# A change to a kernel

A Trainium2 kernel in Tile for eight cores. Each change is traced through the code before it is run; then its result is given, and at the end why.

## The inputs

From the reference program:

~~~python
D_MODEL = 1024
BATCH = 1
SEQ = 1024
DEPTH = 1
MEM_LEN = 256
N_MLSTM_HEADS = 4
MLSTM_HEAD_DIM = 128
MLSTM_WIDTH = N_MLSTM_HEADS * MLSTM_HEAD_DIM
CONV_WIDTH = 4
MLSTM_CHUNK = 128
N_DIFF_HEADS = 4
DIFF_QK_DIM = 64
DIFF_V_DIM = 2 * DIFF_QK_DIM
DIFF_WIDTH = N_DIFF_HEADS * DIFF_V_DIM
Q_BLOCK = 128
N_MEM_HEADS = 4
MEM_HEAD_DIM = 128
MEM_WIDTH = N_MEM_HEADS * MEM_HEAD_DIM
MIX_WIDTH = MLSTM_WIDTH + DIFF_WIDTH + MEM_WIDTH
IN_WIDTHS = (MLSTM_WIDTH, MLSTM_WIDTH, MLSTM_WIDTH,
             2 * N_DIFF_HEADS * DIFF_QK_DIM, 2 * N_DIFF_HEADS * DIFF_QK_DIM, DIFF_WIDTH, DIFF_WIDTH,
             MEM_WIDTH, MEM_WIDTH)
IN_WIDTH = 4608
NORM_EPS = 1e-6
kernel_name = 'hybrid_mlstm_diffattn_memxattn'
_first_inputs = setup_float32
_narrow_inputs = setup_float32
~~~

The reference program's inputs, by name, type and shape, before any split over the cores:

~~~text
x: bfloat16 [1, 1024, 1024]
mem: bfloat16 [1, 256, 1024]
norm_g: bfloat16 [1, 1024]
w_in: bfloat16 [1, 1024, 4608]
conv_w: bfloat16 [1, 4, 512]
conv_b: bfloat16 [1, 512]
wq_m: bfloat16 [1, 4, 128, 128]
wk_m: bfloat16 [1, 4, 128, 128]
wv_m: bfloat16 [1, 4, 128, 128]
w_if: bfloat16 [1, 1536, 8]
b_if: bfloat16 [1, 8]
mnorm_g: bfloat16 [1, 512]
skip_m: bfloat16 [1, 512]
lam_q1: bfloat16 [1, 64]
lam_k1: bfloat16 [1, 64]
lam_q2: bfloat16 [1, 64]
lam_k2: bfloat16 [1, 64]
dnorm_g: bfloat16 [1, 512]
mem_norm_g: bfloat16 [1, 1024]
w_mem_kv: bfloat16 [1, 1024, 1024]
w_out: bfloat16 [1, 1536, 1024]
final_g: bfloat16 [1024]
~~~

## The kernel

This version passes the check below. Parts that the changes do not touch are left out, as marked.

~~~python
from collections import deque
from concourse import mybir, bass
from concourse.libnrt import PhysicalAddress, get_dma_mask_from_physical, logical_to_physical_core_id
from concourse.masks import make_identity
BF = mybir.dt.bfloat16
F32 = mybir.dt.float32
ALU = mybir.AluOpType
ACTF = mybir.ActivationFunctionType
AX = mybir.AxisListType
ENG = mybir.EngineType
GROUPS = [list(range(8))]
NEG = -1.0e30
EPS = 1e-6
HF = (slice(0, 512), slice(512, 1024))
def input_shard_spec():
    return {"x": (None, ("core_a", "core_b", "hbm"), None)}
def bc(ap, shape):
    return ap.to_broadcast(shape)
class Ctx:
    pass
class Banks:
    def __init__(self, nc, ps, wsb, hT, bufs):
        self.bufs = bufs
        self.nc, self.ps, self.wsb, self.hT, self.q = nc, ps, wsb, hT, deque()
    def bank(self, name, shape=(128, 512), dt=F32):
        return self.ps.tile(list(shape), dt, name=name, tag="b", bufs=self.bufs)
    def add(self, cost, fn):
        self.q.append((cost, fn))
    def fill(self, t):
        while self.q and t > 0:
            cost, fn = self.q.popleft()
            fn()
            t -= cost
    def projB(self, i, evac, name):
        for hf in range(2):
            box = []
            def step(k, hf=hf, box=box):
                if k == 0:
                    box.append(self.bank("%s%d" % (name, hf)))
                self.nc.tensor.matmul(box[0][:], self.wsb[:, i, k], self.hT[:, k, HF[hf]], start=(k == 0), stop=(k == 7))
            for k in range(8):
                self.add(0.263, lambda k=k, step=step: step(k))
            self.add(0, lambda hf=hf, box=box: evac(hf, box[0]))
    def projA(self, i, evac, name):
        for g in range(2):
            box = []
            def step(c, k, g=g, box=box):
                if not box:
                    box.append(self.bank("%s%d" % (name, g), (128, 4, 128)))
                t0 = (4 * g + c) * 128
                self.nc.tensor.matmul(box[0][:, c], self.hT[:, k, t0:t0 + 128], self.wsb[:, i, k],
                                      start=(k == 0), stop=(k == 7))
            for c in range(4):
                for k in range(8):
                    self.add(0.066, lambda c=c, k=k, step=step: step(c, k))
            self.add(0, lambda g=g, box=box: evac(g, box[0]))
    def silu2(self, i, th, z, name):
        def evac(h, p):
            self.nc.scalar.activation(out=th[:, HF[h]], in_=p[:], func=ACTF.Tanh, scale=0.5)
            self.nc.vector.scalar_tensor_tensor(out=z[:, HF[h]], in0=th[:, HF[h]], scalar=1.0, in1=p[:],
                                                op0=ALU.add, op1=ALU.mult)
        self.projB(i, evac, name)
def out_x(nc, g):
    g.po = [g.B.bank("po%d" % hf) for hf in range(2)]
    for hf in range(2):
        nc.tensor.matmul(g.po[hf][:], g.ident[:], g.xs[:, HF[hf]], start=True, stop=False)
def out_mm(nc, g, src, r0, w0):
    for r in range(4):
        for hf in range(2):
            nc.tensor.matmul(g.po[hf][:], src[:, r0 + r], g.w_out_sb[:, w0 + r, HF[hf]], start=False, stop=False)
def out_final(nc, g):
    po, fgb, junk, yo = g.po, g.fgb, g.junk, g.yo
    for hf in range(2):
        for r in range(4):
            nc.tensor.matmul(po[hf][:], g.ydall[:, 4 + r], g.w_out_sb[:, 4 + r, HF[hf]], start=False, stop=(r == 3))
    ss2, pf = g.ss2, g.pf
    nc.scalar.activation(out=junk[:, HF[0]], in_=po[0][:], func=ACTF.Square, accum_out=ss2[:, 0:1])
    nc.vector.tensor_tensor(out=pf[:, HF[0]], in0=po[0][:], in1=fgb[:, HF[0]], op=ALU.mult)
    nc.vector.tensor_scalar(ss2[:, 2:3], ss2[:, 0:1], 1.0 / 1024, EPS, ALU.mult, ALU.add)
    nc.scalar.activation(out=junk[:, HF[1]], in_=po[1][:], func=ACTF.Square, accum_out=ss2[:, 1:2])
    nc.scalar.activation(out=ss2[:, 3:4], in_=ss2[:, 1:2], func=ACTF.Sqrt, scale=1.0 / 1024, bias=ss2[:, 2:3])
    nc.vector.tensor_tensor(out=pf[:, HF[1]], in0=po[1][:], in1=fgb[:, HF[1]], op=ALU.mult)
    nc.vector.reciprocal(ss2[:, 4:5], ss2[:, 3:4])
    nc.scalar.activation(out=yo[:, HF[0]], in_=pf[:, HF[0]], func=ACTF.Copy, scale=ss2[:, 4:5])
    nc.vector.tensor_scalar(yo[:, HF[1]], pf[:, HF[1]], ss2[:, 4:5], None, ALU.mult)
def first_proj(nc, g, hook):
    cc, hT4, p0 = g.cc, g.hT4, g.p0
    for c in range(4):
        cc.wait_inc(cc.sems[c], g.inc, acquire=[hT4[:, 2 * c:2 * c + 2]])
    xp = [g.B.bank("p0_ps%d" % hf) for hf in range(2)]
    for k, hf in [(k, hf) for k in range(6) for hf in range(2)] + [(6, 0), (7, 0), (6, 1), (7, 1)]:
        if k == 6 and hf == 0:
            hook()
        nc.tensor.matmul(xp[hf][:], g.wsb[:, 0, k], g.hT[:, k, HF[hf]], start=(k == 0), stop=(k == 7))
    nc.scalar.copy(p0[:, 4:516], xp[0][:])
    nc.scalar.copy(p0[:, 516:1028], xp[1][:])
def mem_setup(nc, g):
    mss, mem, mn, memT, gT_, prmT, B, junk, ident = g.mss, g.mem, g.mn, g.memT, g.gT_, g.prmT, g.B, g.junk, g.ident
    for a in range(2):
        nc.scalar.activation(out=junk[:], in_=mem[:, a], func=ACTF.Square, accum_out=mss[:, a:a + 1])
    nc.vector.memset(g.wg[:], 0.0)
    nc.vector.memset(g.p0[:, 0:4], 0.0)
    nc.vector.tensor_scalar(g.brow[:], bc(g.identf[0:8, 7:8], [8, 512]), 0.5, None, ALU.mult)
    nc.vector.tensor_scalar(mss[:, 0:2], mss[:, 0:2], 1.0 / 1024, EPS, ALU.mult, ALU.add)
    nc.scalar.activation(out=mss[:, 2:4], in_=mss[:, 0:2], func=ACTF.Sqrt)
    nc.scalar.activation(out=g.warm[:, 0:1], in_=g.warm[:, 1:2], func=ACTF.Tanh)
    nc.vector.reciprocal(mss[:, 4:6], mss[:, 2:4])
# ... lines 108 to 125 left out
def kernel(tc, ins, outs):
# ... lines 127 to 129 left out
    SYNC_DEP = mybir.DependencyInfo(mybir.DependencyClass.Sync, mybir.DependencyReason.DATA)
    def rows(ap, k):
        return ap.rearrange("(k p) c -> p k c", p=128)
    g = Ctx()
    with tc.sbuf_pool(name="pool", bufs=1) as pool:
        def sb(shape, dt, name):
            return pool.tile(shape, dt, name=name)
# ... lines 137 to 150 left out
        def load_w(i):
            if i == 3:
                off = hcol + (1 - role) * 512 + 3072
            elif i == 4:
                off = hcol + 4096
            else:
                off = hcol + role * 1536 + 512 * i
            return nc.sync.dma_start(out=wsb[:, i], in_=rows(w_in[:, bass.ds(off, 128)], 8))
# ... lines 159 to 162 left out
        warm = sb([128, 2], F32, "warm")
        nc.vector.memset(warm[:], 1.0)
        nc.scalar.activation(out=warm[:, 0:1], in_=warm[:, 1:2], func=ACTF.Sqrt)
        ident = sb([128, 128], BF, "ident")
# ... lines 167 to 170 left out
        for r, n in ((4, "mnorm_g"), (5, "skip_m"), (6, "dnorm_g"), (7, "conv_b")):
            nc.gpsimd.dma_start(out=prm[r:r + 1, :], in_=ins[n][:, bass.ds(hcol, 128)])
        maskT = sb([128, 128], BF, "maskT")
        nc.vector.memset(maskT[:], 0.0)
        nc.gpsimd.affine_select(out=maskT[:], in_=maskT[:], compare_op=ALU.is_ge, fill=NEG, base=0,
                                pattern=[[1, 128]], channel_multiplier=-1)
        junk = sb([128, 1024], F32, "junk")
# ... lines 178 to 180 left out
        mine = sb([128, 8, 128], BF, "mine")
        hT = sb([128, 8, 1024], BF, "hT")
        hT4 = hT[:].rearrange("p k (r t) -> p k r t", t=128)
        prmT = sb([128, 8], F32, "prmT_sb")
        mss = sb([128, 6], F32, "mss")
        memT = sb([128, 8, 256], BF, "memT")
        mn = [sb([128, 1024], BF, "mn%d" % a) for a in range(2)]
        wT = sb([128, 3, 128], BF, "wT")
        wg = sb([128, 2, 16], BF, "wg")
        diagw = sb([128, 4, 128], BF, "diagw")
        brow = sb([8, 512], BF, "brow")
        mgh = sb([128, 2], F32, "mgh")
        p0 = sb([128, 1028], BF, "p0")
        recv = sb([128, 8, 16], F32, "recv")
        ycall = sb([128, 8, 128], BF, "ycall")
        half = (slice(0, 64), slice(64, 128))
        w_out_sb = sb([128, 12, 1024], BF, "w_out_sb")
        fgb = sb([128, 1024], BF, "fgb")
        yT = sb([128, 8, 128], BF, "yT")
        ymall = sb([128, 8, 128], BF, "ymall")
        ydall = sb([128, 8, 128], BF, "ydall")
        yc = sb([128, 4, 128], BF, "yc")
        zall = sb([128, 8, 128], BF, "zall")
        ym = sb([128, 4, 128], BF, "ym")
        yo = sb([128, 1024], BF, "yo")
        ss2 = sb([128, 6], F32, "ss2")
        pf = sb([128, 1024], F32, "pf")
        yy = sb([128, 8, 1024], BF, "yy")
        with tc.collective(replica_groups=GROUPS, shared_outs=[hT[:], recv[:], ycall[:], ymall[:], ydall[:], zall[:], yy[:]], sems=16) as cc:
            g.cc = cc
            with tc.psum_pool(name="ps", bufs=1) as ps, tc.manual_schedule(engines={ENG.PE, ENG.Activation, ENG.DVE}):
                B = Banks(nc, ps, wsb, hT, 6)
                nc.scalar.activation(out=junk[:, 0:512], in_=xs[:, 0:512], func=ACTF.Square, accum_out=ssa[:, 0:1])
                nc.vector.scalar_tensor_tensor(out=junk[:, 512:], in0=xs[:, 512:], scalar=1.0, in1=xs[:, 512:],
                                               op0=ALU.mult, op1=ALU.mult, accum_out=ssa[:, 1:2])
                nc.vector.tensor_scalar(ssa[:, 1:2], ssa[:, 1:2], 1.0 / 1024, EPS, ALU.mult, ALU.add)
                nc.scalar.activation(out=ssa[:, 2:3], in_=ssa[:, 0:1], func=ACTF.Sqrt, scale=1.0 / 1024, bias=ssa[:, 1:2])
                nc.vector.reciprocal(ssa[:, 3:4], ssa[:, 2:3])
                wps = B.bank("wps")
                def warm_pe(n, wps):
                    for _ in range(n):
                        nc.tensor.matmul(wps[:], ident[:], xs[:, 0:512], start=True, stop=True)
                for hf in range(2):
                    nc.vector.tensor_scalar(xn[:, HF[hf]], xs[:, HF[hf]], ssa[:, 3:4], None, ALU.mult)
                warm_pe(3, wps)
                pg_ps = B.bank("pg_ps", (128, 16), BF)
                nc.tensor.transpose(pg_ps[:], prg[:], ident[0:16, 0:16])
                nc.scalar.copy(gT_[:], pg_ps[:])
                xT = []
                for c in range(4):
                    p = B.bank("xT%d" % c, (128, 2, 128), BF)
                    for k in range(2):
                        nc.tensor.transpose(p[:, k], xn[:, (2 * c + k) * 128:(2 * c + k + 1) * 128], ident[:])
                    xT.append(p)
                warm_pe(5, wps)
                if True:
                    for c in range(4):
                        sl = slice(2 * c, 2 * c + 2)
                        nc.vector.tensor_tensor(out=mine[:, sl], in0=xT[c][:],
                                                in1=bc(gT_[:, sl].unsqueeze(2), [128, 2, 128]), op=ALU.mult)
                        inc = cc.remote_dma_broadcast_einops(hT4[:, sl], mine[:, sl], remote_sem=cc.sems[c],
                                                             repeat="R p k f -> S p k R f")
                    trig0 = cc.triggers[0]
            def after_bcast(dma):
                tc.add_manual_dep(dma.ins, trig0.ins.name, SYNC_DEP, reason="queue behind gather")
                return dma
            def load_tail(trig):
                ds = [nc.sync.dma_start(out=w_out_sb[:, 4 * i:4 * i + 4], in_=rows(ins["w_out"][0][i * 512:(i + 1) * 512, :], 4))
                      for i in (2, 0, 1)]
                ds.append(nc.sync.dma_start(out=fgb[:], in_=ins["final_g"][:].unsqueeze(0).to_broadcast([128, 1024])))
                for d in ds:
                    tc.add_manual_dep(d.ins, trig.ins.name, SYNC_DEP, reason="queue order")
            for n, v in list(locals().items()):
                setattr(g, n, v)
            def send_y(r):
                cc.remote_dma_broadcast_einops((ymall if r == 3 else ydall)[:], yT[:], remote_sem=cc.sems[r + 4], rearrange="R f S t -> S f R t")
            def mul_yc():
                cc.wait_inc(cc.sems[5], 16, acquire=[ycall[:]])
                nc.vector.tensor_tensor(out=yc[:], in0=ycall[:, 0:4], in1=ycall[:, 4:8], op=ALU.mult)
                out_mm(nc, g, yc, 0, 8)
            def wait_y():
                cc.wait_inc(cc.sems[7], 8, acquire=[ymall[:, 0:4]])
                cc.wait_inc(cc.sems[15], 8, acquire=[zall[:, 0:4]])
                nc.vector.tensor_tensor(out=ym[:], in0=ymall[:, 0:4], in1=zall[:, 0:4], op=ALU.mult)
                out_mm(nc, g, ym, 0, 0)
            def wait_yd():
                cc.wait_inc(cc.sems[6], 8, acquire=[ydall[:, 4:8]])
            g.wait_yd = wait_yd
            def send_z(z):
                cc.remote_dma_broadcast_einops(zall[:], z[:].rearrange("p (c t) -> p c t", t=128), remote_sem=cc.sems[15],
                                               rearrange="R f S t -> S f R t")
            g.send_z = send_z
            g.send_y, g.wait_y, g.mul_yc = send_y, wait_y, mul_yc
            with tc.If(pid < 4) as cmp:
                with tc.sbuf_pool(name="mpool", bufs=1) as ap, tc.psum_pool(name="mps", bufs=1) as g.ps:
                    g.B = Banks(nc, g.ps, wsb, hT, 8)
                    mlstm_arm(tc, nc, ins, g, ap)
            with cmp.Else():
                with tc.sbuf_pool(name="dpool", bufs=1) as ap, tc.psum_pool(name="dps", bufs=1) as g.ps:
                    g.B = Banks(nc, g.ps, wsb, hT, 4)
                    diff_arm(tc, nc, ins, g, ap)
            if True:
                for arm in tc.SwitchCoreId([ENG.Pool], n=128):
                    rank = arm.logical % 8
                    phys = lambda r: logical_to_physical_core_id(arm.logical - rank + r, arm.node_id_4, trn_type="TRN2")
                    d = phys(0)
                    pa = PhysicalAddress.from_phys(d)
                    if rank != 0:
                        cc.remote_dma(yy[:, rank], yo[:], remote_sem=cc.sems[7 + rank], pid=pa.pnc, routing_id=pa.rid,
                                      dma_engine_mask=get_dma_mask_from_physical(arm.pa.phys, d))
                    else:
                        cc.wait_entry_barrier(synchronizes=[yy[:]])
                        for r in range(1, 8):
                            n = bin(get_dma_mask_from_physical(phys(r), d)).count("1")
                            cc.wait_inc(cc.sems[7 + r], n, acquire=[yy[:, r]])
        with tc.If(pid == 0):
            nc.scalar.dma_start(out=out[0, 0:128, :], in_=yo[:])
            for r in (1, 2, 3, 4, 5, 6, 7):
                eng = nc.sync if r % 2 else nc.scalar
                eng.dma_start(out=out[0, r * 128:(r + 1) * 128, :], in_=yy[:, r])
def mlstm_arm(tc, nc, ins, g, pool):
    cc = g.cc
    sb = lambda shape, dt, name: pool.tile(shape, dt, name=name)
    ident, identf, maskT, wm, wg, memT, mgh = g.ident, g.identf, g.maskT, g.wm, g.wg, g.memT, g.mgh
    recv, yT, ycall, hT, xm = g.recv, g.yT, g.ycall, g.hT, g.p0
    SC = 128.0 ** -0.5
    B = g.B
    bank, add, fill, mm = B.bank, B.add, B.fill, nc.tensor.matmul
# ... lines 309 to 328 left out
    nM2 = sb([40, 128], BF, "nM2")
    nc.gpsimd.memset(selc[:], 0.0)
    nc.gpsimd.memset(nM2[:], 0.0)
    for r0 in (0, 32):
        nc.gpsimd.tensor_copy(selc[r0:r0 + 8], bc(identf[r0:r0 + 8, r0:r0 + 8].unsqueeze(2), [8, 8, 128]))
    bsend = sb([128, 8, 2], F32, "bsend")
    nc.gpsimd.memset(bsend[:], 0.0)
    nc.gpsimd.tensor_scalar(bsend[:, 0:4], bsel[:].rearrange("p (a s) -> p s a", a=2), 0.25, 1.0, ALU.mult, ALU.mult)
    xcv = sb([128, 1024], BF, "xcv")
    thc = sb([128, 1024], BF, "thc")
    gsb = sb([128, 8, 16], F32, "gsb")
    kn = sb([128, 8, 128], BF, "kn")
    va = sb([128, 8, 129], BF, "va")
    nc.gpsimd.memset(va[:, :, 128:129], 1.0)
    qT = sb([128, 1024], BF, "qT")
    kT = sb([128, 1024], BF, "kT")
    tho = sb([128, 8, 128], BF, "tho")
    sx = sb([128, 1024], BF, "sx")
    thz, zm = (sb([128, 1024], BF, n) for n in ("thz", "zm"))
    qcT = sb([128, 1024], BF, "qcT")
    kmT = sb([128, 256], BF, "kmT")
    vm = sb([128, 2, 129], BF, "vm")
    nc.gpsimd.memset(vm[:, :, 128:129], 1.0)
    mxn = sb([128, 8], F32, "mxn")
    dgm = sb([128, 8, 128], BF, "dgm")
    pT = sb([128, 2, 1024], BF, "pT")
    ocn = sb([128, 8, 128], BF, "ocn")
    rdc = sb([128, 8], F32, "rdc")
    ycT = sb([128, 8, 128], BF, "ycT")
    warm2 = sb([128, 1], F32, "warm2")
    def q_rows(lhs, rhs, evac, name):
        for h in range(2):
            def go(h=h):
                p = bank("%s%d" % (name, h), (128, 4, 128))
                for c in range(4):
                    mm(p[:, c], lhs(4 * h + c), rhs(4 * h + c), start=True, stop=True)
                evac(h, p)
            add(0.27, go)
    def q_cols(w, src, evac, name):
        for hf in range(2):
            def go(hf=hf):
                p = bank("%s%d" % (name, hf))
                mm(p[:], w, src[:, HF[hf]], start=True, stop=True)
                evac(hf, p)
            add(0.263, go)
    def act_copy(dst, scale=1.0):
        return lambda h, p: nc.scalar.activation(out=dst(h), in_=p[:], func=ACTF.Copy, scale=scale)
    def dve_copy(dst, scale=1.0):
        return lambda h, p: nc.vector.tensor_scalar(dst(h), p[:], scale, None, ALU.mult)
    with tc.manual_schedule(engines={ENG.PE, ENG.Activation, ENG.DVE, ENG.Pool}):
        mem_setup(nc, g)
        first_proj(nc, g, lambda: None)
        wT_ps = bank("wT_ps", (128, 3, 128), BF)
        cv = []
        for hf in range(2):
            p = bank("cv%d" % hf)
            cv.append(p)
            mm(p[:], g.prm[:], g.brow[:], start=True, stop=False)
            for j in range(4):
                mm(p[:], g.diagw[:, j], xm[:, 1 + j + hf * 512:1 + j + hf * 512 + 512], start=False, stop=(j == 3))
            if hf == 0:
                for j in range(3):
# ... lines 391 to 397 left out
        for hf in range(2):
# ... lines 399 to 426 left out
        def vm_go(a):
            p = bank("vm_ps%d" % a, (128, 128))
            for k in range(8):
                mm(p[:], memT[:, k, a * 128:(a + 1) * 128], wkv[:, 1, k], start=(k == 0), stop=(k == 7))
            nc.scalar.copy(vm[:, a, 0:128], p[:])
        msp = {}
        def ms_mm(i):
            p = msp[i] = bank("ms_ps%d" % i, (128, 2, 256))
            for c in range(2):
                t0 = (i * 2 + c) * 128
                mm(p[:, c], qcT[:, t0:t0 + 128], kmT[:], start=True, stop=True)
        def ms_red(i):
            nc.vector.tensor_reduce(out=mxn[:, i * 2:i * 2 + 2], in_=msp[i][:], axis=AX.X, op=ALU.max, negate=True)
            for c in range(2):
                nc.gpsimd.tensor_scalar(dgm[:, 2 * i + c], ident[:], mxn[:, 2 * i + c:2 * i + c + 1], 1.0, ALU.mult, ALU.mult)
        cc.wait_inc(cc.sems[4], 8, acquire=[recv[:]])
        gw = sb([128, 10, 8], F32, "gw")
        fa, fe, fl_, lf, P_, F_, u = (gw[:, i] for i in range(7))
        gts = sb([128, 16], F32, "gts")
        R_ = sb([128, 9], F32, "R_")
        nc.vector.memset(R_[:, 0:1], 0.0)
        nc.vector.memset(P_[:, 0:1], 0.0)
        nc.vector.tensor_reduce(out=gts[:], in_=recv[:, 0:4].rearrange("p r f -> p f r"), axis=AX.X, op=ALU.add)
        gt2 = gts[:].rearrange("p (c a) -> p c a", a=2)
        f_ap, i_ap = gt2[:, :, 1], gt2[:, :, 0]
        nc.vector.scalar_tensor_tensor(out=fa, in0=f_ap, scalar=-1.0, in1=f_ap, op0=ALU.mult, op1=ALU.max)
        nc.scalar.activation(out=fe, in_=fa, func=ACTF.Exp, scale=-1.0)
        nc.scalar.activation(out=fl_, in_=fe, func=ACTF.Ln, bias=1.0)
        nc.vector.tensor_copy(kmT[:], km_ps[:])
        fill(2.1)
        nc.vector.scalar_tensor_tensor(out=lf, in0=f_ap, scalar=0.0, in1=fl_, op0=ALU.min, op1=ALU.subtract)
        nc.vector.tensor_tensor_scan(out=P_[:, 1:8], data0=onesf[:, 0:7], data1=lf[:, 0:7], initial=0.0,
                                     op0=ALU.mult, op1=ALU.add)
        F_ps = bank("F_ps", (128, 8))[:]
        mm(F_ps, tri[:], lf, start=True, stop=False)
        mm(F_ps, onesf[:], P_, start=False, stop=True)
        nc.scalar.activation(out=warm2[:], in_=fe[:, 0:1], func=ACTF.Exp)
        nc.vector.tensor_tensor(out=u, in0=i_ap, in1=F_ps, op=ALU.subtract)
        nc.vector.tensor_copy(F_, F_ps)
        fill(0.5)
        uT_ps = bank("uT_ps", (8, 128))
        nc.tensor.transpose(uT_ps[:], u, identf[:])
        Lm = sb([8, 128], F32, "Lm")
        nc.vector.tensor_tensor_scan(out=Lm[:], data0=zf[0:8, :], data1=uT_ps[:], initial=0.0, op0=ALU.max, op1=ALU.max)
        cmx = sb([8, 128], F32, "cmx")
        nc.vector.tensor_copy(cmx[:], bc(Lm[:, 127:128], [8, 128]))
        fill(0.8)
        cm_ps = bank("cm_ps", (128, 8))
        mm(cm_ps[:], cmx[:], identf[0:8, 0:8], start=True, stop=True)
        nc.vector.tensor_tensor_scan(out=R_[:, 1:9], data0=zf[:, 0:8], data1=cm_ps[:], initial=0.0, op0=ALU.max, op1=ALU.max)
        mbs = [bank("mb%d" % h, (128, 4, 128)) for h in range(2)]
        mm(mbs[0][:], ident[:], bc(maskT[:].unsqueeze(1), [128, 4, 128]), start=True, stop=False)
        rc_ps = bank("rc_ps", (8, 1))
        mm(rc_ps[:], R_[0:1, 0:8], onesf[0:1, 0:1], start=True, stop=True)
        nM = sb([8, 128], F32, "nM")
        mm(mbs[1][:], ident[:], bc(maskT[:].unsqueeze(1), [128, 4, 128]), start=True, stop=False)
        rc_sb = sb([8, 1], F32, "rc_sb")
        nc.vector.tensor_copy(rc_sb[:], rc_ps[:])
# ... lines 485 to 487 left out
        E = sb([128, 4, 8], F32, "E")
# ... lines 489 to 491 left out
        D = sb([128, 8, 128], BF, "D")
        W = sb([128, 8, 128], BF, "W")
# ... lines 494 to 522 left out
        def kv(i):
            kvp[i] = bank("kvp%d" % i, (128, 3, 129))
            for c in range(3 * i, min(3 * i + 3, 7)):
                mm(kvp[i][:, c % 3], kn[:, c], vw[:, c], start=True, stop=True)
        def cf(c):
            k = kvp[c // 3][:, c % 3]
            if c == 0:
                nc.vector.tensor_copy(Cf[:, 0], k)
            else:
                nc.vector.scalar_tensor_tensor(out=Cf[:, c], in0=Cf[:, c - 1], scalar=dec[:, c:c + 1], in1=k,
                                               op0=ALU.mult, op1=ALU.add)
            nc.gpsimd.tensor_copy(Cb[:, c], Cf[:, c])
        def w_go(h):
            nc.vector.tensor_tensor(out=W[:, 4 * h:4 * h + 4], in0=scp[h][:], in1=D[:, 4 * h:4 * h + 4], op=ALU.mult)
        def mst_go(a, hf):
            st = bank("mst%d_%d" % (a, hf))
            mm(st[:], kmT[:, a * 128:(a + 1) * 128], qcT[:, HF[hf]], start=True, stop=False)
            mm(st[:], ones_bf[:], dgm[:].rearrange("p c t -> p (c t)")[:, HF[hf]], start=False, stop=True)
            nc.scalar.activation(out=pT[:, a, HF[hf]], in_=st[:], func=ACTF.Exp)
        def av_go(c0):
            cs = range(c0, min(c0 + 3, 8))
            n = len(cs)
            p = bank("oc%d" % c0, (128, 3, 129))
            for c in cs:
                for a in range(2):
                    mm(p[:, c - c0], pT[:, a, c * 128:(c + 1) * 128], vm[:, a], start=(a == 0), stop=(a == 1))
            nc.vector.reciprocal(rdc[:, c0:c0 + n], p[:, 0:n, 128])
            for c in cs:
                if True:
                    nc.scalar.activation(out=ocn[:, c], in_=p[:, c - c0, 0:128], func=ACTF.Copy, scale=rdc[:, c:c + 1])
        def oct_go():
            for h in range(2):
                p = bank("ocT%d" % h, (128, 4, 128), BF)
                for c in range(4):
                    nc.tensor.transpose(p[:, c], ocn[:, 4 * h + c], ident[:])
                if h:
                    nc.vector.tensor_scalar(ycT[:, 4:8], p[:], 0.5, None, ALU.mult)
                else:
                    nc.scalar.activation(out=ycT[:, 0:4], in_=p[:], func=ACTF.Copy, scale=0.5)
            cc.remote_dma_broadcast_einops(ycall[:], ycT[:], remote_sem=cc.sems[5], rearrange="R f S t -> S f R t")
# ... lines 563 to 589 left out
        ms_red(3)
        ht = sb([128, 8, 128], F32, "ht")
        hs = sb([128, 4, 8], F32, "hs")
        hj = sb([128, 128], F32, "hj")
        hj2 = sb([128, 128], F32, "hj2")
        rd = sb([128, 6, 8], F32, "rd")
        dn = sb([128, 8], F32, "dn")
        for c0 in (0, 3, 6):
# ... lines 598 to 600 left out
            for c in cs:
                mm(np_[:, c - c0], W[:, c], va[:, c], start=True, stop=(c == 0))
                if c:
                    mm(np_[:, c - c0], qs[:, c - 1], Cb[:, c - 1], start=False, stop=True)
            for c in cs:
                nc.vector.scalar_tensor_tensor(out=ht[:, c], in0=tho[:, c], scalar=1.0, in1=np_[:, c - c0, 0:128],
                                               op0=ALU.add, op1=ALU.mult, accum_out=hs[:, 0, c:c + 1])
                if c < 5:
                    nc.scalar.activation(out=hj[:], in_=ht[:, c], func=ACTF.Square, accum_out=hs[:, 1, c:c + 1])
            nc.vector.tensor_copy(dn[:, c0:c0 + n], np_[:, 0:n, 128])
        for c in range(5, 8):
            nc.vector.scalar_tensor_tensor(out=hj2[:], in0=ht[:, c], scalar=1.0, in1=ht[:, c], op0=ALU.mult, op1=ALU.mult,
                                           accum_out=hs[:, 1, c:c + 1])
        mst_go(0, 1)
        mst_go(1, 1)
        nc.gpsimd.tensor_scalar(sx[:], xcv[:], mgh[:, 1:2], 1.0, ALU.mult, ALU.mult)
        nc.scalar.activation(out=warm2[:], in_=g.mss[:, 0:1], func=ACTF.Sqrt)
        zps = {}
        B.projB(2, lambda h, p: zps.__setitem__(("m", h), p), "zm_ps")
        fill(3.2)
        nc.vector.scalar_tensor_tensor(out=rd[:, 0], in0=dn[:], scalar=-1.0, in1=dn[:], op0=ALU.mult, op1=ALU.max)
        nc.vector.tensor_tensor(out=rd[:, 0], in0=rd[:, 0], in1=floor, op=ALU.max)
        nc.vector.reciprocal(rd[:, 1], rd[:, 0])
        s_ = rd[:, 1]
        nc.vector.tensor_scalar(hs[:, 2], hs[:, 0], 1.0 / 128, None, ALU.mult)
        nc.vector.scalar_tensor_tensor(out=hs[:, 3], in0=hs[:, 2], scalar=-1.0, in1=hs[:, 2], op0=ALU.mult, op1=ALU.mult)
        nc.vector.scalar_tensor_tensor(out=hs[:, 3], in0=hs[:, 1], scalar=1.0 / 128, in1=hs[:, 3], op0=ALU.mult, op1=ALU.add)
        nc.vector.tensor_tensor(out=rd[:, 2], in0=s_, in1=s_, op=ALU.mult)
        nc.vector.scalar_tensor_tensor(out=rd[:, 2], in0=rd[:, 2], scalar=0.25, in1=hs[:, 3], op0=ALU.mult, op1=ALU.mult)
        nc.vector.tensor_scalar(rd[:, 2], rd[:, 2], 0.0, EPS, ALU.max, ALU.add)
        nc.scalar.activation(out=rd[:, 3], in_=rd[:, 2], func=ACTF.Sqrt)
        av_go(0)
        nc.vector.reciprocal(rd[:, 4], rd[:, 3])
        nc.vector.scalar_tensor_tensor(out=rd[:, 5], in0=rd[:, 4], scalar=0.5, in1=s_, op0=ALU.mult, op1=ALU.mult)
        nc.vector.scalar_tensor_tensor(out=hs[:, 3], in0=hs[:, 2], scalar=-1.0, in1=rd[:, 5], op0=ALU.mult, op1=ALU.mult)
        yn = sb([128, 8, 128], BF, "yn")
        yp = [bank("yp%d" % h, (128, 4, 128), BF) for h in range(2)]
        for c in range(4):
            nc.vector.tensor_scalar(yn[:, c], ht[:, c], hs[:, 2, c:c + 1], rd[:, 5, c:c + 1], ALU.subtract, ALU.mult)
            nc.scalar.activation(out=yn[:, 4 + c], in_=ht[:, 4 + c], func=ACTF.Identity, scale=rd[:, 5, 4 + c:5 + c],
                                 bias=hs[:, 3, 4 + c:5 + c])
        for c in range(8):
            nc.tensor.transpose(yp[c // 4][:, c % 4], yn[:, c], ident[:])
        fill(100)
        def z_ev(k, h, z):
            p = zps[k, h]
            nc.scalar.activation(out=thz[:, HF[h]], in_=p[:], func=ACTF.Tanh, scale=0.5)
            nc.vector.scalar_tensor_tensor(out=z[:, HF[h]], in0=thz[:, HF[h]], scalar=1.0, in1=p[:], op0=ALU.add, op1=ALU.mult)
        for hf in range(2):
            nc.vector.scalar_tensor_tensor(out=yT[:, 4 * hf:4 * hf + 4], in0=yp[hf][:], scalar=mgh[:, 0:1],
                                           in1=sx[:, HF[hf]].rearrange("p (c t) -> p c t", t=128), op0=ALU.mult, op1=ALU.add)
        g.send_y(3)
        for h in range(2):
            z_ev("m", h, zm)
        g.send_z(zm)
        av_go(3)
        av_go(6)
        oct_go()
        nc.scalar.activation(out=warm2[:], in_=g.mss[:, 0:1], func=ACTF.Sqrt)
        out_x(nc, g)
        g.wait_y()
        g.mul_yc()
        g.wait_yd()
        out_final(nc, g)
def diff_arm(tc, nc, ins, g, pool):
    cc = g.cc
    sb = lambda shape, dt, name: pool.tile(shape, dt, name=name)
    ident, p0, yT, ycall, half = g.ident, g.p0, g.yT, g.ycall, g.half
    B = g.B
    bank, add, fill, mm = B.bank, B.add, B.fill, nc.tensor.matmul
    lv = sb([128, 4, 64], BF, "lv")
    for j, n in enumerate(("lam_q1", "lam_k1", "lam_q2", "lam_k2")):
        nc.sync.dma_start(out=lv[:, j], in_=ins[n][:, :].to_broadcast([128, 64]))
    g.after_bcast(g.load_w(2))
    g.after_bcast(g.load_w(4))
    g.after_bcast(g.load_w(3))
    g.load_tail(g.trig0)
    lp = sb([128, 2, 64], F32, "lp")
    lm = sb([128, 4], F32, "lm")
    dg = sb([128, 1], F32, "dg")
    mask = sb([128, 128], BF, "mask")
    nc.gpsimd.memset(mask[:], 0.0)
    nc.gpsimd.affine_select(out=mask[:], in_=mask[:], compare_op=ALU.is_ge, fill=NEG, base=0,
                            pattern=[[-1, 128]], channel_multiplier=1)
    mhalf = sb([128, 1], F32, "mhalf")
    nc.gpsimd.memset(mhalf[:], -0.5)
    va = sb([128, 8, 128], BF, "vda")
    kT = sb([128, 1024], BF, "kTd")
    on = sb([128, 8, 128], BF, "on")
    nmx = sb([128, 8, 2], F32, "nmx")
    ls = sb([128, 8, 2], F32, "ls")
    rl = sb([128, 8, 2], F32, "rl")
    cf = sb([128, 8], F32, "cf")
    oss = sb([128, 4, 8], F32, "oss")
    dj = sb([128, 128], F32, "dj")
    thz, zd, zc = (sb([128, 1024], BF, n) for n in ("thz", "zd", "zc"))
    nlam = lm[:, 2:3]
    P, dcs, pdTs, os_, ops = {}, {}, {}, {}, {}
    def exp_go(j, m, src, n):
        nc.scalar.activation(out=P[j][:, m, 0:n], in_=src, func=ACTF.Exp, bias=nmx[:, j, m:m + 1], accum_out=ls[:, j, m:m + 1])
    def S(j):
        t = slice(4 + j * 128, 4 + (j + 1) * 128)
        n = (j + 1) * 128
        P[j] = pool.tile([128, 2, 1024], BF, name="P%d" % j, tag="P", bufs=3)
        tile_ = None
        for m in range(2):
            h = half[m]
            if j < 4:
                tile_ = tile_ or g.ps.tile([128, 2, 512], F32, name="s%d" % j, tag="s", bufs=2)
                dst = tile_[:, m]
            else:
                dst = g.ps.tile([128, 1024], F32, name="s%d_%d" % (j, m), tag="s", bufs=2)
            for g0 in range(0, n, 512):
                g1 = min(g0 + 512, n)
                mm(dst[:, g0:g1], p0[h, t], kT[h, g0:g1], start=True, stop=(g1 < n))
            mm(dst[:, n - 128:n], ident[:], mask[:], start=False, stop=True)
            if j >= 4:
                nc.vector.tensor_reduce(out=nmx[:, j, m:m + 1], in_=dst[:, 0:n], axis=AX.X, op=ALU.max, negate=True)
                exp_go(j, m, dst[:, 0:n], n)
        if j < 4:
# ... lines 721 to 723 left out
    def C(j):
        nc.vector.reciprocal(rl[:, j], ls[:, j])
        nc.vector.scalar_tensor_tensor(out=cf[:, j:j + 1], in0=ls[:, j, 0:1], scalar=nlam, in1=rl[:, j, 1:2], op0=ALU.mult, op1=ALU.mult)
        dcs[j] = pool.tile([128, 128], BF, name="dc%d" % j, tag="dc", bufs=2)
        nc.gpsimd.tensor_scalar(dcs[j][:], ident[:], cf[:, j:j + 1], 1.0, ALU.mult, ALU.mult)
    def T(j):
        pdTs[j] = pool.tile([128, 1024], BF, name="pdT%d" % j, tag="pdT", bufs=2)
        for i0 in range(0, j + 1, 4):
            i1 = min(i0 + 4, j + 1)
            p = bank("pT%d_%d" % (j, i0))
            for i in range(i0, i1):
                o = slice((i - i0) * 128, (i - i0 + 1) * 128)
                mm(p[:, o], P[j][:, 0, i * 128:(i + 1) * 128], ident[:], start=True, stop=False)
                mm(p[:, o], P[j][:, 1, i * 128:(i + 1) * 128], dcs[j][:], start=False, stop=True)
            dst, src = pdTs[j][:, i0 * 128:i1 * 128], p[:, 0:(i1 - i0) * 128]
            if i0:
                nc.vector.tensor_copy(dst, src)
            else:
                nc.scalar.copy(dst, src)
    def A(j):
        o = os_[j] = bank("o%d" % j, (128, 128))
        for i in range(j + 1):
            mm(o[:], pdTs[j][:, i * 128:(i + 1) * 128], va[:, i], start=(i == 0), stop=(i == j))
        nc.scalar.activation(out=dj[:], in_=o[:], func=ACTF.Square, scale=rl[:, j, 0:1], accum_out=oss[:, 0, j:j + 1])
        nc.gpsimd.tensor_scalar(oss[:, 1, j:j + 1], oss[:, 0, j:j + 1], 1.0 / 128, EPS, ALU.mult, ALU.add)
        nc.gpsimd.tensor_tensor(out=oss[:, 2, j:j + 1], in0=oss[:, 1, j:j + 1], in1=mhalf[:], op=ALU.pow)
    def Y1(j):
        nc.vector.tensor_scalar(on[:, j], os_[j][:], oss[:, 2, j:j + 1], rl[:, j, 0:1], ALU.mult, ALU.mult)
    def Y2(j0, j1):
        op = bank("op%d" % j0, (128, 4, 128), BF)
        for j in range(j0, j1):
            nc.tensor.transpose(op[:, j - j0], on[:, j], ident[:])
        nc.vector.scalar_tensor_tensor(out=yT[:, j0:j1], in0=op[:, 0:j1 - j0], scalar=dg[:],
                                       in1=zd[:, j0 * 128:j1 * 128].rearrange("p (c t) -> p c t", t=128),
                                       op0=ALU.mult, op1=ALU.mult)
    if True:
        nc.scalar.activation(out=g.warm[:, 0:1], in_=g.warm[:, 1:2], func=ACTF.Tanh)
        pt_ps = bank("prmT", (128, 8), BF)
        nc.tensor.transpose(pt_ps[:], g.prm[:], ident[0:8, 0:8])
        nc.scalar.copy(g.prmT[:], pt_ps[:])
        cc.wait_inc(cc.sems[4], 8, acquire=[g.recv[:]])
        first_proj(nc, g, lambda: None)
        def k_ev(h, p):
            if h:
                nc.vector.tensor_scalar(kT[:, HF[h]], p[:], 0.125, None, ALU.mult)
            else:
                nc.scalar.activation(out=kT[:, HF[h]], in_=p[:], func=ACTF.Copy, scale=0.125)
        B.projB(1, k_ev, "k_ps")
        fill(100)
        for j in range(2):
            nc.vector.tensor_tensor(out=lp[:, j], in0=lv[:, 2 * j], in1=lv[:, 2 * j + 1], op=ALU.mult)
        nc.vector.tensor_reduce(out=lm[:, 0:2], in_=lp[:], axis=AX.X, op=ALU.add)
        nc.scalar.activation(out=lm[:, 0:2], in_=lm[:, 0:2], func=ACTF.Exp)
        nc.vector.tensor_scalar(lm[:, 2:3], lm[:, 1:2], lm[:, 0:1], -0.2, ALU.subtract, ALU.add)
        nc.vector.tensor_scalar(dg[:], g.prmT[:, 6:7], 0.5 * 0.8, None, ALU.mult)
        B.projA(2, lambda h, p: nc.scalar.copy(va[:, 4 * h:4 * h + 4, 0:128], p[:]), "v_ps")
        B.silu2(4, thz, zc, "zc_ps")
        add(0, lambda: cc.remote_dma_broadcast_einops(ycall[:], zc[:].rearrange("p (c t) -> p c t", t=128), remote_sem=cc.sems[5],
                                                      rearrange="R f S t -> S f R t"))
        B.silu2(3, thz, zd, "zd_ps")
        for j in range(12):
            if 0 <= j - 4 < 8:
# ... lines 786 to 788 left out
            if 0 <= j - 1 < 8:
                C(j - 1)
            if j < 2 or 3 < j < 7:
                fill(2.1)
            elif j == 7:
                fill(100)
            if 0 <= j - 2 < 8:
                T(j - 2)
            if 0 <= j - 3 < 8:
                A(j - 3)
            if j == 9:
                Y2(0, 4)
            if j == 11:
                Y2(4, 7)
        Y2(7, 8)
        g.send_y(2)
        nc.scalar.activation(out=dj[:, 0:1], in_=lm[:, 0:1], func=ACTF.Sqrt)
        out_x(nc, g)
        g.wait_y()
        g.mul_yc()
        g.wait_yd()
        out_final(nc, g)
~~~

## The check

Each version is built for the chip and then run in the instruction-level simulator with its race detector on. The run must end, and the outputs must be finite and agree with the reference within bounds. A version can fail by a data race, a semaphore race, a deadlock, NaN or inf, wrong values, a read of memory that it has not written, or a refusal by the build. The simulator fills memory that was never written with NaN and refuses most reads of bytes that still belong to an earlier tile. Tile gives a tile its slot at its first write; tiles of one tag take their slots in the order in which the code first writes them, while other ready work may be reordered; a deadlock over slots is found when the kernel is built.

## Change 1, to the kernel above

~~~diff
--- before.py
+++ after.py
@@ -68,11 +68,11 @@
     for r in range(4):
         for hf in range(2):
             nc.tensor.matmul(g.po[hf][:], src[:, r0 + r], g.w_out_sb[:, w0 + r, HF[hf]], start=False, stop=False)
-def out_final(nc, g):
+def out_final(nc, g, src, r0, w0):
     po, fgb, junk, yo = g.po, g.fgb, g.junk, g.yo
     for hf in range(2):
         for r in range(4):
-            nc.tensor.matmul(po[hf][:], g.ydall[:, 4 + r], g.w_out_sb[:, 4 + r, HF[hf]], start=False, stop=(r == 3))
+            nc.tensor.matmul(po[hf][:], src[:, r0 + r], g.w_out_sb[:, w0 + r, HF[hf]], start=False, stop=(r == 3))
     ss2, pf = g.ss2, g.pf
     nc.scalar.activation(out=junk[:, HF[0]], in_=po[0][:], func=ACTF.Square, accum_out=ss2[:, 0:1])
     nc.vector.tensor_tensor(out=pf[:, HF[0]], in0=po[0][:], in1=fgb[:, HF[0]], op=ALU.mult)
@@ -198,7 +198,7 @@
         fgb = sb([128, 1024], BF, "fgb")
         yT = sb([128, 8, 128], BF, "yT")
         ymall = sb([128, 8, 128], BF, "ymall")
-        ydall = sb([128, 8, 128], BF, "ydall")
+        ydall = [sb([128, 8, 128], BF, "ydall%d" % w) for w in range(2)]
         yc = sb([128, 4, 128], BF, "yc")
         zall = sb([128, 8, 128], BF, "zall")
         ym = sb([128, 4, 128], BF, "ym")
@@ -206,7 +206,7 @@
         ss2 = sb([128, 6], F32, "ss2")
         pf = sb([128, 1024], F32, "pf")
         yy = sb([128, 8, 1024], BF, "yy")
-        with tc.collective(replica_groups=GROUPS, shared_outs=[hT[:], recv[:], ycall[:], ymall[:], ydall[:], zall[:], yy[:]], sems=16) as cc:
+        with tc.collective(replica_groups=GROUPS, shared_outs=[hT[:], recv[:], ycall[:], ymall[:], ydall[0][:], ydall[1][:], zall[:], yy[:]], sems=17) as cc:
             g.cc = cc
             with tc.psum_pool(name="ps", bufs=1) as ps, tc.manual_schedule(engines={ENG.PE, ENG.Activation, ENG.DVE}):
                 B = Banks(nc, ps, wsb, hT, 6)
@@ -252,19 +252,18 @@
                     tc.add_manual_dep(d.ins, trig.ins.name, SYNC_DEP, reason="queue order")
             for n, v in list(locals().items()):
                 setattr(g, n, v)
-            def send_y(r):
-                cc.remote_dma_broadcast_einops((ymall if r == 3 else ydall)[:], yT[:], remote_sem=cc.sems[r + 4], rearrange="R f S t -> S f R t")
+            def send_y(dst, src, sem):
+                cc.remote_dma_broadcast_einops(dst[:], src[:], remote_sem=cc.sems[sem], rearrange="R f S t -> S f R t")
             def mul_yc():
                 cc.wait_inc(cc.sems[5], 16, acquire=[ycall[:]])
                 nc.vector.tensor_tensor(out=yc[:], in0=ycall[:, 0:4], in1=ycall[:, 4:8], op=ALU.mult)
-                out_mm(nc, g, yc, 0, 8)
             def wait_y():
                 cc.wait_inc(cc.sems[7], 8, acquire=[ymall[:, 0:4]])
                 cc.wait_inc(cc.sems[15], 8, acquire=[zall[:, 0:4]])
                 nc.vector.tensor_tensor(out=ym[:], in0=ymall[:, 0:4], in1=zall[:, 0:4], op=ALU.mult)
                 out_mm(nc, g, ym, 0, 0)
-            def wait_yd():
-                cc.wait_inc(cc.sems[6], 8, acquire=[ydall[:, 4:8]])
+            def wait_yd(w):
+                cc.wait_inc(cc.sems[(6, 16)[w]], 8, acquire=[ydall[w][:, 4:8]])
             g.wait_yd = wait_yd
             def send_z(z):
                 cc.remote_dma_broadcast_einops(zall[:], z[:].rearrange("p (c t) -> p c t", t=128), remote_sem=cc.sems[15],
@@ -356,6 +355,8 @@
     rdc = sb([128, 8], F32, "rdc")
     ycT = sb([128, 8, 128], BF, "ycT")
     warm2 = sb([128, 1], F32, "warm2")
+    mhalf = sb([128, 4], F32, "mhalf")
+    nc.gpsimd.memset(mhalf[:], -0.5)
     def q_rows(lhs, rhs, evac, name):
         for h in range(2):
             def go(h=h):
@@ -453,7 +454,7 @@
         nc.scalar.activation(out=fe, in_=fa, func=ACTF.Exp, scale=-1.0)
         nc.scalar.activation(out=fl_, in_=fe, func=ACTF.Ln, bias=1.0)
         nc.vector.tensor_copy(kmT[:], km_ps[:])
-        fill(2.1)
+        fill(2.11)
         nc.vector.scalar_tensor_tensor(out=lf, in0=f_ap, scalar=0.0, in1=fl_, op0=ALU.min, op1=ALU.subtract)
         nc.vector.tensor_tensor_scan(out=P_[:, 1:8], data0=onesf[:, 0:7], data1=lf[:, 0:7], initial=0.0,
                                      op0=ALU.mult, op1=ALU.add)
@@ -614,10 +615,18 @@
         mst_go(0, 1)
         mst_go(1, 1)
         nc.gpsimd.tensor_scalar(sx[:], xcv[:], mgh[:, 1:2], 1.0, ALU.mult, ALU.mult)
-        nc.scalar.activation(out=warm2[:], in_=g.mss[:, 0:1], func=ACTF.Sqrt)
         zps = {}
-        B.projB(2, lambda h, p: zps.__setitem__(("m", h), p), "zm_ps")
-        fill(3.2)
+        B.projB(2, lambda h, p: zps.__setitem__(h, p), "zm_ps")
+        def z_ev(h):
+            p = zps[h]
+            nc.scalar.activation(out=thz[:, HF[h]], in_=p[:], func=ACTF.Tanh, scale=0.5)
+            nc.vector.scalar_tensor_tensor(out=zm[:, HF[h]], in0=thz[:, HF[h]], scalar=1.0, in1=p[:], op0=ALU.add, op1=ALU.mult)
+        def yn_s(h):
+            q = slice(4 * h, 4 * h + 4)
+            nc.vector.scalar_tensor_tensor(out=rd[:, 5, q], in0=rd[:, 4, q], scalar=0.5, in1=s_[:, q], op0=ALU.mult, op1=ALU.mult)
+            if h:
+                nc.vector.scalar_tensor_tensor(out=hs[:, 3, q], in0=hs[:, 2, q], scalar=-1.0, in1=rd[:, 5, q], op0=ALU.mult, op1=ALU.mult)
+        fill(2.11)
         nc.vector.scalar_tensor_tensor(out=rd[:, 0], in0=dn[:], scalar=-1.0, in1=dn[:], op0=ALU.mult, op1=ALU.max)
         nc.vector.tensor_tensor(out=rd[:, 0], in0=rd[:, 0], in1=floor, op=ALU.max)
         nc.vector.reciprocal(rd[:, 1], rd[:, 0])
@@ -628,40 +637,42 @@
         nc.vector.tensor_tensor(out=rd[:, 2], in0=s_, in1=s_, op=ALU.mult)
         nc.vector.scalar_tensor_tensor(out=rd[:, 2], in0=rd[:, 2], scalar=0.25, in1=hs[:, 3], op0=ALU.mult, op1=ALU.mult)
         nc.vector.tensor_scalar(rd[:, 2], rd[:, 2], 0.0, EPS, ALU.max, ALU.add)
-        nc.scalar.activation(out=rd[:, 3], in_=rd[:, 2], func=ACTF.Sqrt)
+        for h in range(2):
+            q = slice(4 * h, 4 * h + 4)
+            nc.gpsimd.tensor_tensor(out=rd[:, 4, q], in0=rd[:, 2, q], in1=mhalf[:], op=ALU.pow)
         av_go(0)
-        nc.vector.reciprocal(rd[:, 4], rd[:, 3])
-        nc.vector.scalar_tensor_tensor(out=rd[:, 5], in0=rd[:, 4], scalar=0.5, in1=s_, op0=ALU.mult, op1=ALU.mult)
-        nc.vector.scalar_tensor_tensor(out=hs[:, 3], in0=hs[:, 2], scalar=-1.0, in1=rd[:, 5], op0=ALU.mult, op1=ALU.mult)
+        av_go(3)
+        z_ev(0)
         yn = sb([128, 8, 128], BF, "yn")
         yp = [bank("yp%d" % h, (128, 4, 128), BF) for h in range(2)]
+        yn_s(0)
         for c in range(4):
             nc.vector.tensor_scalar(yn[:, c], ht[:, c], hs[:, 2, c:c + 1], rd[:, 5, c:c + 1], ALU.subtract, ALU.mult)
-            nc.scalar.activation(out=yn[:, 4 + c], in_=ht[:, 4 + c], func=ACTF.Identity, scale=rd[:, 5, 4 + c:5 + c],
-                                 bias=hs[:, 3, 4 + c:5 + c])
-        for c in range(8):
-            nc.tensor.transpose(yp[c // 4][:, c % 4], yn[:, c], ident[:])
+            if c == 1:
+                yn_s(1)
+        for c in range(4, 8):
+            nc.scalar.activation(out=yn[:, c], in_=ht[:, c], func=ACTF.Identity, scale=rd[:, 5, c:c + 1], bias=hs[:, 3, c:c + 1])
+        fill(1.1)
+        for c in range(4):
+            nc.tensor.transpose(yp[0][:, c], yn[:, c], ident[:])
         fill(100)
-        def z_ev(k, h, z):
-            p = zps[k, h]
-            nc.scalar.activation(out=thz[:, HF[h]], in_=p[:], func=ACTF.Tanh, scale=0.5)
-            nc.vector.scalar_tensor_tensor(out=z[:, HF[h]], in0=thz[:, HF[h]], scalar=1.0, in1=p[:], op0=ALU.add, op1=ALU.mult)
+        av_go(6)
+        for c in range(4, 8):
+            nc.tensor.transpose(yp[1][:, c - 4], yn[:, c], ident[:])
         for hf in range(2):
             nc.vector.scalar_tensor_tensor(out=yT[:, 4 * hf:4 * hf + 4], in0=yp[hf][:], scalar=mgh[:, 0:1],
                                            in1=sx[:, HF[hf]].rearrange("p (c t) -> p c t", t=128), op0=ALU.mult, op1=ALU.add)
-        g.send_y(3)
-        for h in range(2):
-            z_ev("m", h, zm)
+        g.send_y(g.ymall, yT, 7)
+        z_ev(1)
         g.send_z(zm)
-        av_go(3)
-        av_go(6)
         oct_go()
         nc.scalar.activation(out=warm2[:], in_=g.mss[:, 0:1], func=ACTF.Sqrt)
         out_x(nc, g)
         g.wait_y()
+        g.wait_yd(0)
+        out_mm(nc, g, g.ydall[0], 4, 4)
         g.mul_yc()
-        g.wait_yd()
-        out_final(nc, g)
+        out_final(nc, g, g.yc, 0, 8)
 def diff_arm(tc, nc, ins, g, pool):
     cc = g.cc
     sb = lambda shape, dt, name: pool.tile(shape, dt, name=name)
@@ -685,6 +696,9 @@
     mhalf = sb([128, 1], F32, "mhalf")
     nc.gpsimd.memset(mhalf[:], -0.5)
     va = sb([128, 8, 128], BF, "vda")
+    yTw = [yT, sb([128, 8, 128], BF, "yT1")]
+    nc.gpsimd.memset(yTw[0][:, 4:8], 0.0)
+    nc.gpsimd.memset(yTw[1][:, 0:4], 0.0)
     kT = sb([128, 1024], BF, "kTd")
     on = sb([128, 8, 128], BF, "on")
     nmx = sb([128, 8, 2], F32, "nmx")
@@ -749,11 +763,15 @@
         nc.gpsimd.tensor_tensor(out=oss[:, 2, j:j + 1], in0=oss[:, 1, j:j + 1], in1=mhalf[:], op=ALU.pow)
     def Y1(j):
         nc.vector.tensor_scalar(on[:, j], os_[j][:], oss[:, 2, j:j + 1], rl[:, j, 0:1], ALU.mult, ALU.mult)
+    def warm(j, n):
+        w = bank("w%d" % j)
+        for _ in range(n):
+            mm(w[:], ident[:], pdTs[j][:, 0:512], start=True, stop=True)
     def Y2(j0, j1):
         op = bank("op%d" % j0, (128, 4, 128), BF)
         for j in range(j0, j1):
             nc.tensor.transpose(op[:, j - j0], on[:, j], ident[:])
-        nc.vector.scalar_tensor_tensor(out=yT[:, j0:j1], in0=op[:, 0:j1 - j0], scalar=dg[:],
+        nc.vector.scalar_tensor_tensor(out=yTw[j0 // 4][:, j0:j1], in0=op[:, 0:j1 - j0], scalar=dg[:],
                                        in1=zd[:, j0 * 128:j1 * 128].rearrange("p (c t) -> p c t", t=128),
                                        op0=ALU.mult, op1=ALU.mult)
     if True:
@@ -798,13 +816,18 @@
                 A(j - 3)
             if j == 9:
                 Y2(0, 4)
+                g.send_y(g.ydall[0], yTw[0], 6)
+            if 7 < j < 11:
+                warm(j - 3, 2)
             if j == 11:
                 Y2(4, 7)
+        warm(7, 3)
         Y2(7, 8)
-        g.send_y(2)
+        g.send_y(g.ydall[1], yTw[1], 16)
         nc.scalar.activation(out=dj[:, 0:1], in_=lm[:, 0:1], func=ACTF.Sqrt)
         out_x(nc, g)
         g.wait_y()
         g.mul_yc()
-        g.wait_yd()
-        out_final(nc, g)
+        out_mm(nc, g, g.yc, 0, 8)
+        g.wait_yd(1)
+        out_final(nc, g, g.ydall[1], 4, 4)
~~~

### Trace

1. Hunks in order.
- `out_final` takes `src, r0, w0`; it writes `po`.
- `ydall` becomes two [128, 8, 128] BF tiles (2 KiB more per partition), both in `shared_outs`; `sems=17`.
- `send_y(dst, src, sem)`; `mul_yc` loses its `out_mm`; `wait_yd(w)` waits on semaphore 6 or 16.
- mlstm arm: `mhalf` [128, 4]; two fills become 2.11 (from 2.1 and 3.2); `z_ev`, `yn_s`; Pool pow in place of Sqrt and reciprocal; `av_go`, transposes and `z_ev` reordered; new tail order.
- diff arm: `yTw`, two memsets, PE `warm` on tag "b", two sends on semaphores 6 and 16, new tail.

2. `out_final` and the accumulation groups. `out_x` starts both `po` banks with `start=True, stop=False`. On mlstm cores the order is `out_mm(ym, 0, 0)`, `out_mm(ydall[0], 4, 4)`, then `out_final(g.yc, 0, 8)`. Weight rows 0..3, 4..7 and 8..11 are each used once, with the stop at `r == 3`. On diff cores the order is ym with 0, yc with 8, then `ydall[1]` with 4..7. All twelve rows are covered in both arms. `g.yc` and `g.ydall` come from the `locals()` loop, which runs after both exist.

3. Which core reads which `ydall`? With `"R f S t -> S f R t"`, chunk S of a sender goes to core S and lands at index R. Diff senders have R = 4..7, matching `ydall[w][:, 4:8]`. Chunks 0..3 are for mlstm cores, 4..7 for diff cores. `Y2(0, 4)` writes `yTw[0][:, 0:4]`; `Y2(4, 7)` gives 4//4 = 1 and `Y2(7, 8)` gives 7//4 = 1, so `yTw[1][:, 4:8]` is filled. The other halves get `memset` 0.0, so no unwritten byte is sent. Core 0 reads `ydall[0]`, core 4 reads `ydall[1]`: the values are right.

4. Ordering of the source tiles. `yTw[0]` is complete at j = 9: Y1 of rows 0..3 belongs to the left-out lines of the loop, as it did for the old `Y2(0, 4)`. Nothing writes `yTw[0]` after its send, since later Y2 calls go to `yTw[1]`. The early send therefore has no overwrite behind it.

5. Semaphore counts per receiver. Each `wait_inc(..., 8)` covers four senders. The `ydall[0]` broadcast goes to all eight cores and raises semaphore 6 on all eight. The `ydall[1]` broadcast raises 16 on all eight. The waits: mlstm calls only `g.wait_yd(0)`, hence semaphore 6 on cores 0..3; diff calls only `g.wait_yd(1)`, hence 16 on cores 4..7. So on cores 4..7 semaphore 6 climbs by 8 and nothing waits; on cores 0..3 semaphore 16 climbs by 8 and nothing waits.

6. Does another wait cover those arrivals? Core 5 waits on 4, 5, 7, 15 and 16, and the gather semaphores. Semaphore 16 is raised by a different DMA from the same senders, issued later. The Trainium skill's DMA page says DMAs are not ordered through an engine and that only the full completion increment shows the data has landed. So a met 16 does not order the increments of 6 on core 5. On core 0, `wait_y` and `wait_yd(0)` both precede any proof that the last diff sends (16) landed; core 0 may reach the end of the collective with those still arriving.

7. Did the version before leave any increment unwaited? Semaphore 4: mlstm reads `recv`; the diff arm never uses it, yet has `cc.wait_inc(cc.sems[4], 8, acquire=[g.recv[:]])`. Semaphores 5, 7, 15 and 6 were waited in both arms, the gather ones in `first_proj`; 8..14 are raised on core 0 alone and waited there. Every increment had a receiver's wait, even where the data was not wanted. The change breaks that on 6 and 16. What the exit of `tc.collective` does with its semaphores is not printed; any clear or reuse after it would be unordered with these increments.

8. mlstm fills. `projB(2)` queues eight steps of 0.263, an evac of 0, and the same again. `fill(2.11)`: after eight steps 0.006 remains, the evac sets `zps[0]`, and step 0 of half 1 runs, opening `zm_ps1`. So `z_ev(0)` finds its key if the queue was empty beforehand; lines 563 to 589, which would show that, are left out. `fill(1.1)` and `fill(100)` complete half 1 before `z_ev(1)`.

9. mlstm banks, 8 slots of tag "b". Live around `yp`: `zm_ps1`, `oc0`, `oc3`, `yp0`, then `oc6` and `yp1`; `zm_ps0` is freed by `z_ev(0)`. Later come `ocT0`, `ocT1`, `po0`, `po1`, after the `oc` and `yp` readers. Does the PE wait on itself? `yp[0]` transposes need `yn` 0..3 on DVE, which needs `yn_s(0)`, which needs the Pool pow; the Pool needs only `rd[:, 2]` from earlier DVE work. `av_go(6)` follows, and its reciprocal stands after `yn` on DVE. No cycle.

10. Operands of the pow: `rd[:, 2, q]`, `mhalf` [128, 4] and `rd[:, 4, q]`, all F32 in SBUF, on GpSimd, with no PSUM. `mhalf` is memset before. `yn_s(0)` writes `rd[:, 5, 0:4]` before its readers; `yn_s(1)` writes `rd[:, 5, 4:8]` and `hs[:, 3, 4:8]` before the ACT Identity calls. `rd[:, 3]` has no reader left.

11. diff `warm`. Calls: j = 8 reads `pdTs[5]`, j = 9 `pdTs[6]`, j = 10 `pdTs[7]`, and `pdTs[7]` again at the end. With bufs=2, pdT5 is displaced by pdT7, first written in T(7) at j = 9, after `warm(5, 2)`. Columns 0:512 are written for j ≥ 3. Banks at j = 9: pT7_0, pT7_4, o6, op0, w6, four slots; o6 is freed by the next iteration's Y1 while the others are freed by their own evacuation or last matmul. No closed wait results. The three-matmul `warm` only rewrites its own bank.

12. Tail order across arms. mlstm waits for semaphore 6 after sending `ymall`, `zall` and `ycall`; diff sends `ydall[0]` at j = 9, before its first wait on mlstm's late sends. No circular wait.

13. Weighing. Arithmetic, banks, slots and operands hold up. The doubtful place is the 8 increments left without a wait on semaphore 6 (cores 4..7) and on 16 (cores 0..3), unordered with whatever ends the collective, in a program that formerly waited for every one. A semaphore race is the forecast; the unseen exit leaves room for a pass.

Verdict before the run: it fails with a semaphore race (chance of passing: 38 in 100).

### Result

The version failed with a semaphore race.

~~~text
concourse.bass_interp.WorkerRaceCondition: Worker process crashed during simulation: 1 (exit code 1), 2 (exit code 1), 3 (exit code 1), 4 (exit code 1), 5 (exit code 1), 6 (exit code 1), 7 (exit code 1), 8 (exit code 1)
Worker 1 raised bass_rust.SemaphoreRace: Pool (I-3944) clears semaphore 117:collective_16_88 from 16 to 0 but is not ordered after these increments of it, which may then land after it:
core 7 (I-1453) (incremented it to 10)
core 5 (I-1453) (incremented it to 12)
core 4 (I-1453) (incremented it to 14)
core 6 (I-1453) (incremented it to 16)
(The other workers' errors are in this exception's `raised`, and on stderr.)
~~~

## Trying a fix

Steps 5 to 7 found it. `collective_16_88` is slot 16 on an mlstm core: the join pads the unannounced 8, then cores 4 to 7 raise it to 10, 12, 14 and 16, unordered with Pool's clear. Slot 6 on diff cores has the same slip; each arm must announce both.

~~~diff
--- before.py
+++ after.py
@@ -674,4 +674,5 @@
         g.mul_yc()
         out_final(nc, g, g.yc, 0, 8)
+        g.wait_yd(1)
 def diff_arm(tc, nc, ins, g, pool):
     cc = g.cc
@@ -832,2 +833,3 @@
         g.wait_yd(1)
         out_final(nc, g, g.ydall[1], 4, 4)
+        g.wait_yd(0)
~~~

Both arms now announce 8 on slots 6 and 16, so no padding is added, and the wait at the kernel's end covers all four senders before the clear. The declarations hold no engine and allocate nothing; they follow each arm's last read, as harmless as the diff arm's unused wait on slot 4. The remaining risk is a second fault, in the early send or the reordered mlstm tail, that the race hid. Chance of passing: 88 in 100.

The patched version passed the check.

The pass confirms that, with both slots announced in both arms, the end waits for the senders' real counts; the patched version was not run on a chip. The patch cures the fault and gives up nothing of the change: the split `ydall` and the early send stay. No run tested either hunk alone, and the printed message names only slot 16, so the mirror case on slot 6 rests on the code.

## Why change 1 failed

The tools follow a rule that decides the case: at a join, an arm that announced less on a slot is padded to the largest arm's total, and the wait at the end asks only for that total. The pad alone can meet it. Before the change, both arms called `wait_yd()` on slot 6, so no pad stood in for real increments.

On a chip no wrong output is shown by the printed code or the message: no core reads the unwaited buffer; but by the message the increments may land after the clear.

The trace in hindsight. Steps 5 to 7 decided it: they paired each send with its waits and found slot 16 without one on cores 0..3 and slot 6 without one on cores 4..7. They lacked the pad. Step 5's "nothing waits" is false for that reason: no wait stands in that core's own arm, but the end of the kernel does wait for 8 on the slot, and the pad meets that wait.

Step 13 is false in "the 8 increments left without a wait": each receiver gets four increments of 2, a count of 8, and the wait at the kernel's end does ask for 8 on the slot.

The result answers step 7's doubt about a clear: Pool does clear the slot.

Steps 4, 8 and 11 rest in part on left-out lines: the Y1 calls, and the queue before `fill(2.11)`.

To carry over. When a slot is raised on cores of both arms of an If, as after one broadcast is split over two slots, check that every arm announces the count its core receives there, unless something else orders those increments before the clear. Otherwise the join's pad can meet the final wait in place of the remote increments.
